# Gate projection reordered: the ga gate is built inside the finished x tile with its halves swapped, attention scratch moves to its own slot, and lane pacing is retuned

A Trainium2 kernel in Tile, reviewed for correctness before it was run.

## The reference

~~~python
import math
import jax, jax.numpy as jnp
from jax import lax
import numpy as np
D_MODEL = 2048
BATCH = 1
SEQ = 256
DEPTH = 1
SSM_WIDTH = D_MODEL // 2
SSM_GROUP = 16
SSM_GROUPS = SSM_WIDTH // SSM_GROUP
SSM_STATE = 64
DT_MIN = 0.001
DT_MAX = 0.1
ATTN_HEADS = 8
HEAD_DIM = 128
ATTN_WIDTH = ATTN_HEADS * HEAD_DIM
MOBA_BLOCK = 256
MOBA_TOPK = 3
Q_BLOCK = 128
REL_BUCKETS = 32
REL_MAX_DIST = 128
D_FF = 4 * D_MODEL
N_MOD = 6
EPS = 1e-6
NEG_INF = -1e30
IN_WIDTH = SSM_WIDTH + 3 * ATTN_WIDTH + 2 * D_MODEL
kernel_name = "hybrid_s5_moba_gated_block"
def rms_norm(x, g):
    x32 = x.astype(jnp.float32)
    y = x32 * lax.rsqrt(jnp.mean(x32 * x32, axis=-1, keepdims=True) + EPS)
    return (y * g.astype(jnp.float32)).astype(x.dtype)
def _ssm_combine(lhs, rhs):
    a_re1, a_im1, b_re1, b_im1 = lhs
    a_re2, a_im2, b_re2, b_im2 = rhs
    a_re = a_re2 * a_re1 - a_im2 * a_im1
    a_im = a_re2 * a_im1 + a_im2 * a_re1
    b_re = a_re2 * b_re1 - a_im2 * b_im1 + b_re2
    b_im = a_re2 * b_im1 + a_im2 * b_re1 + b_im2
    return (a_re, a_im, b_re, b_im)
def s5_branch(u, a_re, a_im, log_dt, b_re, b_im, c_re, c_im, d_skip, w_glu, b_glu):
    bsz, seq_len, _ = u.shape
    f32 = jnp.float32
    u32 = u.astype(f32).reshape(bsz, seq_len, SSM_GROUPS, SSM_GROUP)
    a_re = a_re.astype(f32)
    a_im = a_im.astype(f32)
    dt = jnp.exp(log_dt.astype(f32))[:, None]
    mag = jnp.exp(dt * a_re)
    abar_re = mag * jnp.cos(dt * a_im)
    abar_im = mag * jnp.sin(dt * a_im)
    den = a_re * a_re + a_im * a_im
    p_re = abar_re - 1.0
    f_re = (p_re * a_re + abar_im * a_im) / den
    f_im = (abar_im * a_re - p_re * a_im) / den
    b_re = b_re.astype(f32)
    b_im = b_im.astype(f32)
    bbar_re = f_re[..., None] * b_re - f_im[..., None] * b_im
    bbar_im = f_re[..., None] * b_im + f_im[..., None] * b_re
    bu_re = jnp.einsum('blgp,gnp->blgn', u32, bbar_re)
    bu_im = jnp.einsum('blgp,gnp->blgn', u32, bbar_im)
    a_seq_re = jnp.broadcast_to(abar_re, bu_re.shape)
    a_seq_im = jnp.broadcast_to(abar_im, bu_im.shape)
    _, _, s_re, s_im = lax.associative_scan(
        _ssm_combine, (a_seq_re, a_seq_im, bu_re, bu_im), axis=1)
    y = (jnp.einsum('blgn,gpn->blgp', s_re, c_re.astype(f32))
         - jnp.einsum('blgn,gpn->blgp', s_im, c_im.astype(f32)))
    y = y.reshape(bsz, seq_len, SSM_WIDTH) + d_skip.astype(f32) * u32.reshape(bsz, seq_len, SSM_WIDTH)
    y = jax.nn.gelu(y).astype(u.dtype)
    return y * jax.nn.sigmoid(y @ w_glu + b_glu)
def t5_bucket(rel):
    n = jnp.maximum(rel, 0)
    max_exact = REL_BUCKETS // 2
    nf = jnp.maximum(n, 1).astype(jnp.float32)
    large = max_exact + (jnp.log(nf / max_exact) / math.log(REL_MAX_DIST / max_exact)
                         * (REL_BUCKETS - max_exact)).astype(jnp.int32)
    large = jnp.minimum(large, REL_BUCKETS - 1)
    return jnp.where(n < max_exact, n, large)
def moba_attention(q, k, v, rel_bias):
    bsz, seq_len = q.shape[0], q.shape[1]
    n_blk = -(-seq_len // MOBA_BLOCK)
    pad = n_blk * MOBA_BLOCK - seq_len
    n_sel = min(MOBA_TOPK, n_blk - 1)
    q = q.transpose(0, 2, 1, 3)
    k = jnp.pad(k.transpose(0, 2, 1, 3), ((0, 0), (0, 0), (0, pad), (0, 0)))
    v = jnp.pad(v.transpose(0, 2, 1, 3), ((0, 0), (0, 0), (0, pad), (0, 0)))
    kb = k.reshape(bsz, ATTN_HEADS, n_blk, MOBA_BLOCK, HEAD_DIM)
    vb = v.reshape(bsz, ATTN_HEADS, n_blk, MOBA_BLOCK, HEAD_DIM)
    kmean = jnp.mean(kb.astype(jnp.float32), axis=3).astype(k.dtype)
    bias_table = rel_bias.T
    head_ix = jnp.arange(ATTN_HEADS)
    n_qblk = seq_len // Q_BLOCK
    scale = HEAD_DIM ** -0.5
    blk_off = jnp.arange(MOBA_BLOCK)
    def one_block(i):
        b = i // n_qblk
        q0 = (i % n_qblk) * Q_BLOCK
        own = q0 // MOBA_BLOCK
        qc = lax.dynamic_slice_in_dim(lax.dynamic_index_in_dim(q, b, 0, keepdims=False),
                                      q0, Q_BLOCK, axis=1)
        kb_b = lax.dynamic_index_in_dim(kb, b, 0, keepdims=False)
        vb_b = lax.dynamic_index_in_dim(vb, b, 0, keepdims=False)
        q_pos = q0 + jnp.arange(Q_BLOCK)
        k_own = lax.dynamic_index_in_dim(kb_b, own, 1, keepdims=False)
        v_own = lax.dynamic_index_in_dim(vb_b, own, 1, keepdims=False)
        rel_own = q_pos[:, None] - (own * MOBA_BLOCK + blk_off)[None, :]
        s_own = (jnp.einsum('hqd,hsd->hqs', qc, k_own).astype(jnp.float32) * scale
                 + bias_table[:, t5_bucket(rel_own)].astype(jnp.float32))
        s_own = jnp.where(rel_own[None] >= 0, s_own, NEG_INF)
        if n_sel == 0:
            p = jax.nn.softmax(s_own, axis=-1).astype(v.dtype)
            return jnp.einsum('hqs,hsd->hqd', p, v_own)
        gate = jnp.einsum('hqd,hnd->hqn', qc, kmean[b]).astype(jnp.float32)
        gate = jnp.where(jnp.arange(n_blk) < own, gate, NEG_INF)
        _, sel = lax.top_k(gate, n_sel)
        valid = jnp.arange(n_sel) < own
        kg = kb_b[head_ix[:, None, None], sel]
        vg = vb_b[head_ix[:, None, None], sel]
        rel_sel = q_pos[None, :, None, None] - (sel[..., None] * MOBA_BLOCK + blk_off)
        s_sel = (jnp.einsum('hqd,hqksd->hqks', qc, kg).astype(jnp.float32) * scale
                 + bias_table[head_ix[:, None, None, None], t5_bucket(rel_sel)].astype(jnp.float32))
        s_sel = jnp.where(valid[None, None, :, None], s_sel, NEG_INF)
        s = jnp.concatenate([s_sel.reshape(ATTN_HEADS, Q_BLOCK, n_sel * MOBA_BLOCK), s_own], axis=-1)
        p = jax.nn.softmax(s, axis=-1).astype(v.dtype)
        p_sel = p[..., :n_sel * MOBA_BLOCK].reshape(ATTN_HEADS, Q_BLOCK, n_sel, MOBA_BLOCK)
        return (jnp.einsum('hqks,hqksd->hqd', p_sel, vg)
                + jnp.einsum('hqs,hsd->hqd', p[..., n_sel * MOBA_BLOCK:], v_own))
    o = lax.map(one_block, jnp.arange(bsz * n_qblk))
    o = o.reshape(bsz, n_qblk, ATTN_HEADS, Q_BLOCK, HEAD_DIM).transpose(0, 1, 3, 2, 4)
    return o.reshape(bsz, seq_len, ATTN_WIDTH)
def setup_inputs(seed: int = 0) -> dict:
    key = jax.random.key(seed)
    ks = jax.random.split(key, 24)
    f32 = jnp.float32
    nrm = lambda k, shape, s: jax.random.normal(k, shape, f32) * s
    n_idx = jnp.arange(SSM_STATE, dtype=f32)
    a_re = -0.5 + nrm(ks[4], (DEPTH, SSM_GROUPS, SSM_STATE), 0.01)
    a_im = math.pi * n_idx + nrm(ks[5], (DEPTH, SSM_GROUPS, SSM_STATE), 0.01)
    log_dt = jax.random.uniform(ks[6], (DEPTH, SSM_GROUPS), f32,
                                math.log(DT_MIN), math.log(DT_MAX))
    return {
        "x": nrm(ks[0], (BATCH, SEQ, D_MODEL), 1.0),
        "c": nrm(ks[1], (BATCH, D_MODEL), 1.0),
        "rel_bias": nrm(ks[2], (REL_BUCKETS, ATTN_HEADS), 0.5),
        "w_ada": nrm(ks[3], (DEPTH, D_MODEL, N_MOD * D_MODEL), 0.5 * D_MODEL ** -0.5),
        "b_ada": nrm(ks[7], (DEPTH, N_MOD * D_MODEL), 0.02),
        "norm_mix_g": 1.0 + nrm(ks[8], (DEPTH, D_MODEL), 0.02),
        "w_in": nrm(ks[9], (DEPTH, D_MODEL, IN_WIDTH), D_MODEL ** -0.5),
        "ssm_a_re": a_re,
        "ssm_a_im": a_im,
        "ssm_log_dt": log_dt,
        "ssm_b_re": nrm(ks[10], (DEPTH, SSM_GROUPS, SSM_STATE, SSM_GROUP), (2 * SSM_GROUP) ** -0.5),
        "ssm_b_im": nrm(ks[11], (DEPTH, SSM_GROUPS, SSM_STATE, SSM_GROUP), (2 * SSM_GROUP) ** -0.5),
        "ssm_c_re": nrm(ks[12], (DEPTH, SSM_GROUPS, SSM_GROUP, SSM_STATE), (2 * SSM_STATE) ** -0.5),
        "ssm_c_im": nrm(ks[13], (DEPTH, SSM_GROUPS, SSM_GROUP, SSM_STATE), (2 * SSM_STATE) ** -0.5),
        "ssm_d": nrm(ks[14], (DEPTH, SSM_WIDTH), 1.0),
        "w_glu": nrm(ks[15], (DEPTH, SSM_WIDTH, SSM_WIDTH), SSM_WIDTH ** -0.5),
        "b_glu": nrm(ks[16], (DEPTH, SSM_WIDTH), 0.02),
        "w_proj_ssm": nrm(ks[17], (DEPTH, SSM_WIDTH, D_MODEL), SSM_WIDTH ** -0.5),
        "w_proj_attn": nrm(ks[18], (DEPTH, ATTN_WIDTH, D_MODEL), ATTN_WIDTH ** -0.5),
        "w_out": nrm(ks[19], (DEPTH, D_MODEL, D_MODEL), D_MODEL ** -0.5),
        "norm_mlp_g": 1.0 + nrm(ks[20], (DEPTH, D_MODEL), 0.02),
        "w_ff1": nrm(ks[21], (DEPTH, D_MODEL, D_FF), D_MODEL ** -0.5),
        "w_ff2": nrm(ks[22], (DEPTH, D_FF, D_MODEL), D_FF ** -0.5),
        "norm_final_g": 1.0 + nrm(ks[23], (D_MODEL,), 0.02),
    }
def reference(x, c, rel_bias, w_ada, b_ada, norm_mix_g, w_in, ssm_a_re, ssm_a_im, ssm_log_dt,
              ssm_b_re, ssm_b_im, ssm_c_re, ssm_c_im, ssm_d, w_glu, b_glu, w_proj_ssm,
              w_proj_attn, w_out, norm_mlp_g, w_ff1, w_ff2, norm_final_g):
    bsz, seq_len, _ = x.shape
    split_at = [SSM_WIDTH, SSM_WIDTH + ATTN_WIDTH, SSM_WIDTH + 2 * ATTN_WIDTH,
                SSM_WIDTH + 3 * ATTN_WIDTH, SSM_WIDTH + 3 * ATTN_WIDTH + D_MODEL]
    c_act = jax.nn.silu(c)
    for l in range(DEPTH):
        mod = c_act @ w_ada[l] + b_ada[l]
        sh1, sc1, g1, sh2, sc2, g2 = [m[:, None, :] for m in jnp.split(mod, N_MOD, axis=-1)]
        h = rms_norm(x, norm_mix_g[l]) * (1.0 + sc1) + sh1
        proj = h @ w_in[l]
        u, q, k, v, ga, gb = jnp.split(proj, split_at, axis=-1)
        y_ssm = s5_branch(u, ssm_a_re[l], ssm_a_im[l], ssm_log_dt[l], ssm_b_re[l], ssm_b_im[l],
                          ssm_c_re[l], ssm_c_im[l], ssm_d[l], w_glu[l], b_glu[l])
        shp = (bsz, seq_len, ATTN_HEADS, HEAD_DIM)
        y_att = moba_attention(q.reshape(shp), k.reshape(shp), v.reshape(shp), rel_bias)
        merged = (jax.nn.sigmoid(ga) * (y_ssm @ w_proj_ssm[l])
                  + jax.nn.sigmoid(gb) * (y_att @ w_proj_attn[l]))
        x = x + g1 * (merged @ w_out[l])
        h2 = rms_norm(x, norm_mlp_g[l]) * (1.0 + sc2) + sh2
        x = x + g2 * (jnp.square(jax.nn.relu(h2 @ w_ff1[l])) @ w_ff2[l])
    return rms_norm(x, norm_final_g)
_drawn_inputs = setup_inputs
def setup_inputs(seed=0):
    import zlib
    import numpy as np
    out = dict(_drawn_inputs(seed))
    spreads = {}
    factors = {'rel_bias': 3.412,
     'norm_mix_g': 8.0,
     'ssm_a_re': 64.0,
     'ssm_a_im': 64.0,
     'ssm_log_dt': 64.0,
     'ssm_b_re': 64.0,
     'ssm_b_im': 64.0,
     'ssm_c_re': 64.0,
     'ssm_c_im': 64.0,
     'w_glu': 2.732,
     'b_glu': 64.0,
     'norm_mlp_g': 6.184,
     'norm_final_g': 8.323}
    for name, (base, spread) in spreads.items():
        noise = np.random.default_rng([zlib.crc32(name.encode()), seed]).standard_normal(out[name].shape)
        drawn = base * np.exp(spread * noise) if base else spread * noise
        out[name] = __import__('jax').numpy.asarray(drawn.astype(out[name].dtype))
    for name, factor in factors.items():
        out[name] = (out[name] * factor).astype(out[name].dtype)
    return out
~~~

## The kernel before

This version passed the check below.

Parts that the change does not touch are left out, as marked.

~~~python
import math
from contextlib import ExitStack, nullcontext
import numpy as np
import concourse.bacc as bacc
import concourse.bass as bass
import concourse.tile as tile
from concourse import mybir
from concourse.bass_utils import run_bass_kernel_spmd as _run
from concourse.masks import make_identity
F32 = mybir.dt.float32
F32R = mybir.dt.float32r
I32 = mybir.dt.int32
AF = mybir.ActivationFunctionType
OP = mybir.AluOpType
AX = mybir.AxisListType
P = 128
S = 256
D = 2048
KT = D // P
DFF = 8192
H = 8
EPS = 1e-6
NEG = -1e30
MAGIC = 12582912.0
LOG2E = 1.4426950408889634
LN2H = 0.693145751953125
LN2L = math.log(2.0) - LN2H
INV2PI = 1.0 / (2.0 * math.pi)
PI1 = 6.28125
PI2 = float(np.float32(np.round((2 * math.pi - PI1) * 2.0 ** 20) / 2.0 ** 20))
PI3 = 2 * math.pi - PI1 - PI2
SIN2PI = 2.0 * math.pi * (1.0 - 2.0 ** -21)
GELU_A = math.sqrt(0.044715)
GELU_B = math.sqrt(2.0 / math.pi)
VL = 383
OFF = 300
HOT = 4000
OF1 = 3000
SR1 = .27
SR2 = 1.4
SC = 1.0
NS = 2
SL = 18
R1 = .92
R2 = .56
R3 = .0
R4 = .5
RS0 = .6
RS1 = .3
RS2 = .3
RS3 = .7
GR = (4, 6, 6)
RAT = 1.5
RSS = .43
RPA = .75
RWO = .6
RM = 1.05
NP = 4
TW = 3
TF = 3
def _bucket_onehot():
    d = np.arange(256)
    nf = np.maximum(d, 1).astype(np.float32)
    large = 16 + (np.log(nf / np.float32(16)) / np.float32(math.log(8.0)) * np.float32(16)).astype(np.int32)
    b = np.where(d < 16, d, np.minimum(large, 31))
    oh = np.zeros((32, VL), np.float32)
    oh[b, 255 - d] = 1.0
    return oh
class Kern:
    def __init__(self, ctx, tc, a, out):
        self.tc, self.nc, self.a, self.out = tc, tc.nc, a, out
        e = ctx.enter_context
        self.cp = e(tc.tile_pool(name="cp", bufs=1))
        self.big = e(tc.tile_pool(name="big", bufs=1))
        self.wp = e(tc.tile_pool(name="wp", bufs=3))
        self.ps = e(tc.tile_pool(name="ps", bufs=1, space=bass.MemoryType.PSUM))
        self.dr = e(tc.tile_pool(name="dr", bufs=1, space=bass.MemoryType.DRAM))
        self.lanes = {}
        self.early = True
        self.last = self.gate = self.hgate = self.agate = None
# ... lines 81 to 86 left out
    def bank(self, name):
        return self.ps.tile([P, 512], F32, name=name, tag="mm", bufs=5)
    def four(self, name):
        if self.turn is None:
            return [self.bank(f"{name}{b}") for b in range(4)]
        self.turn = not self.turn
        if self.turn:
            return [self.bank(f"{name}{b}") for b in range(4)]
        return [self.bank(f"{name}0")] + [self.aux(f"{name}{b}") for b in range(1, 4)]
    def aux(self, name):
        return self.ps.tile([P, 512], F32, name=name, tag="ax", bufs=3)
    def tmp(self, name):
        return self.bank(name) if self.early else self.aux(name)
    def slot(self, tag, shape, dt=F32, name=None):
        return self.big.tile(shape, dt, name=name or tag, tag=tag, bufs=1)
# ... lines 102 to 105 left out
    def idle(self, n):
        o = self.aux("unread")[:, 0:S]
        for _ in range(n):
            with self.after(self.adac):
                self.nc.tensor.matmul(o, self.whi[:, 0:P], self.whi[:, 0:S], start=True, stop=True)
    def lane(self, name, jobs, rate, credit=0.0):
        self.lanes[name] = [list(jobs), rate, credit]
    def pace(self, name, rate):
# ... lines 114 to 124 left out
    def load(self, src, kt, c0):
        w = self.wp.tile([P, 1024], F32, name="wraw", tag="wraw", bufs=7)
        if isinstance(kt, list):
            rows = src[kt[0] * P:(kt[0] + 2) * P, c0:c0 + 512].rearrange("(k p) c -> p k c", p=P)
            self.last = self.nc.sync.dma_start(w.rearrange("p (k c) -> p k c", k=2), rows)
        else:
            self.last = self.nc.sync.dma_start(w, src[kt * P:(kt + 1) * P, c0:c0 + 1024])
        return w
    def split(self, hi, lo, src):
        with self.after(self.hgate):
            h = self.nc.scalar.copy(hi, src)
        with self.after(self.gate):
            s = self.nc.vector.tensor_sub(lo, src, hi.bitcast(F32))
        self.done.append((s, h))
        return s
    def stream(self, src, kts, c0, homes=()):
        homes = list(homes)
        for kt in kts:
            with self.tc.high_priority(offset=OFF):
                w = self.load(src, kt, c0)
                if homes:
                    hi, lo = homes.pop(0)
                else:
                    hi = self.wp.tile([P, 1024], F32R, name="whi", tag="whi", bufs=4)
                    lo = self.wp.tile([P, 1024], F32R, name="wlo", tag="wlo", bufs=4)
                self.gate, self.hgate = self.gates.pop(0) if self.gates else (None, None)
                self.split(hi, lo, w)
                self.gate = self.hgate = None
            if not isinstance(kt, list):
                self.want(kt)
            yield kt, hi, lo
            self.step()
    def gemm_t(self, src, kts, c0, xh, xl, koff=0, mid={}, homes=()):
        nc = self.nc
        banks = self.four("pt")
        n = len(kts)
        for i, (kt, hi, lo) in enumerate(self.stream(src, kts, c0, homes)):
            kx = kt - koff
            if i in mid:
                mid[i]()
            for blk in range(8):
                o = banks[blk // 2][:, (blk % 2) * S:(blk % 2 + 1) * S]
# ... lines 167 to 171 left out
                if blk == 3:
                    self.mid = self.mm
            self.whi = hi
        return banks
    def gemm_d(self, src, kts, c0, x2):
        nc = self.nc
        banks = self.four("pd")
        pairs = self.pairs(list(kts))
        n = len(pairs)
        for i, (ks, hi, lo) in enumerate(self.stream(src, pairs, c0)):
            for blk in range(4):
                for k, kt in enumerate(ks):
# ... lines 184 to 188 left out
        return banks
    def gemm_n(self, src, kts, c0, xh, xl, koff=0, tail=1):
        nc = self.nc
        banks = self.four("pn")
        n = len(kts)
        held, prev = [], None
        for i, unit in enumerate(self.stream(src, kts, c0)):
            u = (i,) + unit
            held.append(u)
# ... lines 198 to 214 left out
    def ada_first(self, j, kt, done, home=None, gate=None):
# ... lines 216 to 218 left out
        def load(i):
            if home is None:
                w = st[i] = self.wp.tile([P, 1024], F32, name="wraw", tag="wraw", bufs=7)
            else:
                w = st[i] = home[i]
            with self.after(self.last):
                ld = nc.sync.dma_start(w, self.a["wan"][j, kt, i])
            if self.early or home is not None:
                self.last = ld
        def total(i):
# ... lines 229 to 237 left out
            if i == 1:
                acc = self.s4[:, 512 + P * n:640 + P * n]
                self.acopy = nc.scalar.copy(acc, p)
                st["acc"], st["last"] = acc, m
        def fold(gate=None):
# ... lines 243 to 247 left out
    def ada_job(self, vec, k0, n, done, ring=None):
        nc, v = self.nc, self.nc.vector
        pc = self.cp.tile([P, 2 * n], F32, name="pc", tag=f"pc{n}", bufs=3)
        st = {}
        def load(i):
            w = st[i] = ring.pop(0) if ring else self.wp.tile([P, 1024], F32, name="wraw", tag="wraw", bufs=7)
# ... lines 254 to 258 left out
        def total(i):
# ... lines 260 to 263 left out
            if i == 2 * n - 1:
                s = self.cp.tile([P, n], F32, name="pcs", tag=f"pcs{n}", bufs=2)
# ... lines 266 to 268 left out
    def shift_job(self, row, wb):
        nc, v = self.nc, self.nc.vector
        st = {}
        def load(i):
            w = st[i] = self.wp.tile([P, 1024], F32, name="wraw", tag="wraw", bufs=7)
# ... lines 274 to 283 left out
    def ada_wide(self, vec, k0, n, done, ring):
        nc, v = self.nc, self.nc.vector
        pc = self.cp.tile([P, n], F32, name="pw", tag=f"pw{n}", bufs=3)
# ... lines 287 to 308 left out
    def ringed(self, units, free):
# ... lines 310 to 327 left out
        return jobs
    def ada_bcast(self, cols, dst, gate=None):
        p = self.aux("adab")
        for i in range(4):
            with self.after(gate):
                self.nc.tensor.matmul(p[:, i * P:(i + 1) * P], cols[:, i:i + 1].to_broadcast([P, P]), self.ident,
                                      start=True, stop=True)
        self.nc.scalar.copy(dst, p)
    def col(self, name, n):
        return self.cp.tile([P, n], F32, name=name, tag=name)
# ... lines 338 to 366 left out
    def load_x(self):
        self.x = self.slot("X16", [P, 2, D], name="x")
        def piece(t, c):
            with self.after(None if self.early else self.last):
                self.nc.sync.dma_start(self.x[:, t, c], self.a["x"][0, t * P:(t + 1) * P, c])
        return [lambda t=t, c=c: piece(t, slice(c, c + 1024)) for c in (0, 1024) for t in range(2)]
    def rstd(self, ss, n, name):
        nc = self.nc
        v = self.cp.tile([P, n], F32, name=name + "v", tag=name + "v")
        s = self.cp.tile([P, n], F32, name=name + "s", tag=name + "s")
        t = self.cp.tile([P, n], F32, name=name + "t", tag=name + "t")
# ... lines 378 to 406 left out
    def make_h1(self, k0, A, B, n=2):
        nc = self.nc
        h = self.big.tile([P, 2, S], F32, name="htmp", tag="htmp", bufs=1)
# ... lines 410 to 414 left out
    def bias_prep(self):
# ... lines 416 to 418 left out
        vec = self.cp.tile([P, 3, H], F32, name="bvec", tag="bvec")
        rb = self.cp.tile([32, H], F32, name="rb", tag="rb")
# ... lines 421 to 428 left out
    def bias_write(self):
# ... lines 430 to 433 left out
        row = self.dr.tile([1, 3 * P * H], F32, name="scr1")
        nc.gpsimd.dma_start(row[0].rearrange("(c p h) -> p c h", p=P, h=H), vec)
        self.scr = self.dr.tile([32, 3 * P * H], F32, name="scr")
# ... lines 437 to 466 left out
    def ssm_params(self):
# ... lines 468 to 503 left out
        AB = self.col("AB", 128)
        A = AB.rearrange("p (c k j) -> p c k j", c=2, k=2)
# ... lines 506 to 575 left out
    def ssm_build1(self, part):
# ... lines 577 to 582 left out
        if part == 0:
            return self.cmul(c[:, 2], c[:, 3], self.fr, self.fi, c[:, 0], c[:, 1])
        elif part < 3:
            x = (c[:, 2], c[:, 3]) if part == 1 else (bp[:, 0, :, 3], bp[:, 1, :, 3])
            return self.cmul(bp[:, 0, :, 4 - part], bp[:, 1, :, 4 - part], *A1, *x)
        else:
            return self.cmul(bp[:, 0, :, 0:2], bp[:, 1, :, 0:2], *A2, bp[:, 0, :, 2:4], bp[:, 1, :, 2:4])
    def ssm_build2(self, i, b):
# ... lines 591 to 593 left out
        for k in range(8):
            for h in range(2):
                q = slice(64 * h, 64 * h + 64)
                nc.tensor.matmul(p[q, k * 64:(k + 1) * 64], self.VT[q, i, 8 * b + k, :], self.ident[q, q],
                                 start=True, stop=True)
        nc.scalar.copy(self.VT[:, i, 8 * b:8 * b + 8, :], p.rearrange("q (k n) -> q k n", n=64))
    def ssm_build3(self, part):
        c = self.cc
# ... lines 602 to 606 left out
    def ssm_build4(self):
# ... lines 608 to 613 left out
        def spread(b):
            nr = self.tt[:, b % 2].rearrange("p (i j s c) -> p i j s c", i=2, s=4, c=16)
            for i in range(2):
                nc.scalar.copy(nr[:, i], self.cmp[:, 2 + i, 8 * b:8 * b + 8, None, :].to_broadcast([P, 8, 4, 16]))
        def block(b):
            nr = self.tt[:, b % 2].rearrange("p (i j s c) -> p i j s c", i=2, s=4, c=16)
# ... lines 620 to 640 left out
    def ssm_builds(self):
        return ([self.bias_prep, self.ssm_load_bc] + [lambda: None] * 3 + [self.bias_write]
                + sum([self.parts(self.ssm_build1, i) for i in range(4)], []) + [self.ssm_cc]
                + sum([self.parts(self.ssm_build3, i) for i in (0, 1)], [])
                + [lambda i=i, b=b: self.ssm_build2(i, b) for i in range(2) for b in range(4)] + self.ssm_build4())
    def pairs(self, kts):
        return [kts[i:i + 2] for i in range(0, len(kts), 2)]
    def make_h(self, x, kts, A, B, gate=None, to=None):
        nc = self.nc
        self.h_lo = []
        ah, al = to or (self.ah, self.al)
        for ks in self.pairs(kts):
            p = self.tmp("trh")
# ... lines 654 to 658 left out
            h = self.big.tile([P, 2, S], F32, name="htmp", tag="htmp", bufs=1)
# ... lines 660 to 665 left out
            o = slice(ks[0], ks[-1] + 1)
            self.h_lo.append(self.split(ah[:, o, :], al[:, o, :], h[:, 0:len(ks), :]))
    def attn1(self, h):
        nc, v = self.nc, self.nc.vector
        s = self.asc[:, h % 2, 0:384]
        qT, kT = self.qk[:, 0, h, :], self.qk[:, 1, h, :]
        p = self.aux("sco")
# ... lines 673 to 677 left out
        st = self.cp.tile([P, 6], F32, name="ast", tag="ast", bufs=2)
# ... lines 679 to 685 left out
    def attn2(self, h):
        nc = self.nc
        s, pT = self.asc[:, h % 2, 0:384], self.asc[:, h % 2, 384:768]
        p2 = self.aux("ptr")
        for i in range(3):
            nc.tensor.transpose(p2[:, i * P:(i + 1) * P], s[:, i * P:(i + 1) * P], self.ident)
        nc.scalar.copy(pT, p2[:, 0:384])
    def attn3(self, h):
        nc = self.nc
        pT = self.asc[:, h % 2, 384:768]
        p3 = self.aux("pav")
        hs = slice(h * P, (h + 1) * P)
        nc.tensor.matmul(p3[:, 0:S], self.v[:, 0, hs], pT[:, 0:S], start=True, stop=True)
        nc.tensor.matmul(p3[:, P:S], self.v[:, 1, hs], pT[:, S:384], start=False, stop=True,
                         skip_group_check=True)
        nc.scalar.copy(self.yatt[:, h, :], p3[:, 0:S])
    def attn_jobs(self):
        def job(*fs):
# ... lines 704 to 723 left out
    def hop_out(self):
        self.yT = self.slot("S3", [P, 4, 8, 64], name="yT")
        self.hop(True, self.nc.gpsimd)
    def ssm_start(self):
        self.rw = self.slot("SV", [P, 4, 512], name="rw")
        self.sri = self.slot("S3", [P, 2, 2, 512], name="sri")
        self.tbl = self.slot("T", [P, 2, 2, 512], name="tbl")
        self.nc.vector.memset(self.sri.rearrange("p e i (j c) -> p (e i j) c", c=64)[:, :, 0:1], 0.0)
# ... lines 732 to 780 left out
    def ssm_ys(self, b):
        nc = self.nc
        p = self.aux("ys")
        for k in range(8):
            c = slice(k * 64, (k + 1) * 64)
            j = 4 * k + b
            for i in range(3):
                for h in range(2):
# ... lines 789 to 792 left out
                    else:
                        nc.tensor.matmul(p[q, c], self.RT[q, j, :], self.U2[q, b, c], start=False, stop=True)
        nc.scalar.copy(self.U2[:, b, :], p)
    def ssm_gelu(self):
        nc, v = self.nc, self.nc.vector
        for h in range(4):
            y = self.U2[:, h, :]
            t = self.big.tile([P, 512], F32, name="gt", tag="htmp", bufs=1)
# ... lines 801 to 806 left out
    def body(self):
        nc, a, v = self.nc, self.a, self.nc.vector
        with self.hot():
# ... lines 810 to 817 left out
            nc.scalar.activation(self.col("dum0", 1), self.eps, AF.Silu)
            x = self.x = self.slot("X16", [P, KT, S], name="xt")
            for i in range(4):
                nc.sync.dma_start(x[:, 4 * i:4 * i + 4, :], a["xt"][:, 4 * i:4 * i + 4, :])
            self.cz = self.tz0[:, 1536:2048].rearrange("p (k m) -> p k m", k=KT)
            nc.gpsimd.memset(self.cz, 0.0)
            nc.scalar.activation(rc, rc, AF.Silu)
# ... lines 825 to 830 left out
        self.consts()
        A1, B1 = self.col("A1", KT), self.col("B1", KT)
        A2, B2 = self.col("A2", KT), self.col("B2", KT)
        def fin_scale(vec, A, g, k0, n):
            s = slice(k0, k0 + n)
# ... lines 836 to 854 left out
        def totals(parts):
# ... lines 856 to 858 left out
            for units, fold, last in parts:
                fold(parts[1][2]())
        win = a["w_in"][0]
        with self.tc.high_priority(offset=OF1):
            self.norm1()
            a2 = self.slot("A2", [P, 2, KT, S], F32R, name="ah")
            self.ah, self.al = a2[:, 0], a2[:, 1]
            parts0 = modn(0)
            for units, fold, last in parts0:
# ... lines 868 to 880 left out
        def follow(kt):
            def f():
                with self.tc.high_priority(offset=OF1):
                    parts = modn(kt, homes[kt], (self.mid, self.mm))
                    for units, fold, last in parts:
                        for ld, tot in units:
                            ld()
                    self.scale1(kt, n=1)
                    totals(parts)
                    self.idle(8)
                    self.make_h1(kt, A1, B1, 1)
                    self.gates = [(None, self.acopy)] + ([(None, self.done[-1][1])] * 3 if kt == 3 else [])
            return f
        self.early = False
        self.qk = self.slot("S1", [P, 2, 8, S], name="qk")
        self.v = self.slot("SV", [P, 2, 1024], name="v")
        self.uT = self.slot("S3", [P, 4, 8, 64], name="uT")
        def qk_evac(i, banks, add):
            for b in range(4):
                d = self.qk[:, i, 2 * b:2 * b + 2, :]
                src = banks[b].rearrange("p (k s) -> p k s", s=S)
                if add:
                    v.tensor_add(d, d, src)
                else:
                    nc.scalar.copy(d, src)
        def v_evac(banks, add):
            for b in range(4):
                d = self.v[:, b // 2, (b % 2) * 512:(b % 2 + 1) * 512]
                if add:
                    v.tensor_add(d, d, banks[b])
                else:
                    nc.scalar.copy(d, banks[b])
        def u_evac(banks, add):
            for b in range(4):
                d = self.uT[:, :, 2 * b:2 * b + 2, :]
                src = banks[b].rearrange("p (k c s) -> p s k c", k=2, s=4)
                if add:
                    v.tensor_add(d, d, src)
                else:
                    nc.scalar.copy(d, src)
        gpart = {}
        def g_evac(banks, add):
            if add:
                self.ga = self.slot("X16", [P, KT, S], name="ga")
            else:
                gpart["p"] = self.slot("S4", [P, 8, S], name="gp")
            for b in range(4):
                s = slice(2 * b, 2 * b + 2)
                src = banks[b].rearrange("p (k s) -> p k s", s=S)
                if add:
                    v.tensor_add(self.ga[:, s, :], gpart["p"][:, s, :], src)
                else:
                    nc.scalar.copy(gpart["p"][:, s, :], src)
        g1t = {}
        def gcol(vec, ch, acc):
            s = self.cp.tile([P, 4], F32, name="gc", tag=f"gc{ch}", bufs=1)
            v.tensor_add(s, acc, self.bada[vec][:, 4 * ch:4 * ch + 4])
            return s
        def fin_g1(ch):
            def f(acc):
                g1t[ch] = gcol(2, ch, acc)
            return f
        def g1_row(ch):
            while ch not in g1t:
                self.lanes["ada"][0].pop(0)()
            if ch == 0:
                g1t["t"] = self.slot("S4", [P, D], name="g1b")
            self.ada_bcast(g1t[ch], g1t["t"][:, ch * 512:(ch + 1) * 512])
        late = self.ahead(mod2(0) + sum([self.ada_job(2, 4 * ch, 4, fin_g1(ch)) for ch in range(4)], [])
                          + mod2(1) + mod2(2) + mod2(3))
        def qkvu(which, g0, g1):
            kts = range(groups[g0][0], sum(groups[g1]))
            if which < 2:
                qk_evac(which, self.gemm_t(win, kts, 1024 + 1024 * which, self.ah, self.al), g0)
            elif which == 2:
                v_evac(self.gemm_n(win, kts, 3072, self.ah, self.al), g0)
            elif which == 4:
                g_evac(self.gemm_t(win, kts, 4096, self.ah, self.al), g0)
            else:
                u_evac(self.gemm_t(win, kts, 0, self.ah, self.al), g0)
        ready = [0, 2]
        def hjob(k0):
            def f():
                self.make_h1(k0, A1, B1)
                ready.append(k0)
                if k0 == 8:
                    self.lanes["ada"][1] = R2
                if k0 == 14:
                    self.lanes["ada"][1] = R3
                    self.lanes["ssm"][1] = SR2
            return f
        def want(kt):
            while kt // 2 >= len(ready):
                self.lanes["ada"][0].pop(0)()
        self.want = want
        nop = lambda: None
        units = []
        wide = [h[:, 2 * i:2 * i + 2, :].rearrange("p k c -> p (k c)") for h in (hv, hq) for i in range(2)]
        ring = wide * 3 + wide[2:4] * 6
        for k0 in range(4, KT, 2):
            units += mod1(k0, 2, ring) + [(None, hjob(k0))]
        free = {None: range(4)}
        free.update({i: (i + 4,) for i in range(8)})
        free.update({i: (i + 2,) for i in range(10, 22)})
        def drain(n):
            while len(ready) < n:
                self.lanes["ada"][0].pop(0)()
        self.drain = drain
        self.lane("second", [follow(kt) for kt in (1, 2, 3)], 1.0)
        self.lane("xr", [nop] * 3 + [lambda k0=k0: self.scale1(k0, self.done[-1][0]) for k0 in range(4, KT, 2)], .5)
        jobs = self.ringed(units, free)
        self.lane("ada", [nop] * 3 + jobs[0:1] + [nop] * 2 + jobs[1:] + late, R1)
        self.lane("ssm", [nop] * SL + self.ssm_builds(), 1.0)
        for u in ((0, 0, 0), (1, 0, 0), (2, 0, 0), (3, 0, 0), (4, 0, 1), (3, 1, 1), (2, 1, 1), (1, 1, 1), (0, 1, 2),
                  (4, 2, 2), (3, 2, 2)):
            qkvu(*u)
            if u == (4, 0, 1):
                self.lanes["ssm"][1] = SR1
        self.want = lambda kt: None
        self.hop_in()
        self.flush("ssm")
        self.lanes["ada"][1] = R4
        self.bias_load()
        qkvu(1, 2, 2)
        qkvu(2, 2, 2)
        ga = self.ga
        self.asc = ga[:, 8:14, :].rearrange("p k s -> p (k s)").rearrange("p (i n) -> p i n", i=2)
        self.yatt = self.slot("S5", [P, 8, S], name="yatt")
        gb = self.slot("S1", [P, KT, S], name="gb")
        tabs = {}
        def start():
            self.ssm_start()
            tabs[0] = self.ssm_table(0)
        def scan(b):
            self.ssm_scan(b)
        bgl = []
        for b in range(4):
            bgl += [lambda b=b: self.ssm_in(b, tabs), lambda b=b: scan(b)]
            if b:
                bgl.append(lambda b=b: self.ssm_ys(b - 1))
        bgl.append(lambda: self.ssm_ys(3))
        bgl.append(self.ssm_gelu)
        bgl.append(self.hop_out)
        self.lane("m", self.attn_jobs() + [start], RAT, 1.0)
        self.lanes["ada"][1] = RS0
        def to_ssm():
            self.flush("m")
            self.lane("m", bgl, RSS)
            self.lanes["ada"][1] = RS1
        for i in range(1, 4):
            if i == 3:
                self.lanes["ada"][1] = RS2
            dst, c0 = ((ga, 4096), (ga, 5120), (gb, 6144), (gb, 7168))[i]
            banks = self.gemm_t(win, range(KT), c0, self.ah, self.al, mid={8: to_ssm} if i == 1 else {})
            for b in range(4):
                nc.scalar.copy(dst[:, (i % 2) * 8 + 2 * b:(i % 2) * 8 + 2 * b + 2, :],
                               banks[b].rearrange("p (k s) -> p k s", s=S))
        self.flush("m")
        self.lanes["ada"][1] = RS3
        def sig(t, q):
            d = t[:, 4 * q:4 * q + 4, :].rearrange("p k s -> p (k s)")
            with self.after(self.done[-1][1]):
                nc.scalar.activation(d, d, AF.Sigmoid)
        self.lane("sig", [lambda t=t, q=q: sig(t, q) for t in (gb, ga) for q in range(4)], 1.0)
        yh = self.slot("SV", [P, 8, S], F32R, name="yh")
        yl = self.slot("T", [P, 8, S], F32R, name="yl")
        for k in range(4):
            self.split(yh[:, 2 * k:2 * k + 2], yl[:, 2 * k:2 * k + 2], self.yatt[:, 2 * k:2 * k + 2])
        def proj_attn(cg):
            banks = self.gemm_t(a["w_proj_attn"][0], range(8), cg * 1024, yh, yl)
            for b in range(4):
                d = gb[:, cg * 8 + 2 * b:cg * 8 + 2 * b + 2, :].rearrange("p k s -> p (k s)")
                v.tensor_mul(d, d, banks[b])
        proj_attn(0)
        self.lanes["ada"][1] = RPA
        yy = self.slot("VT", [P, 2, 8, S], F32R, name="yy")
        yT = self.yT.rearrange("p s k c -> p k s c")
        sc4 = lambda z: z.rearrange("p k (s c) -> p k s c", s=4)
        self.gate, self.hgate = self.done[-4]
        for k in range(4):
            self.split(sc4(yy[:, 0, 2 * k:2 * k + 2]), sc4(yy[:, 1, 2 * k:2 * k + 2]), yT[:, 2 * k:2 * k + 2])
        self.gate = self.hgate = None
        banks = self.gemm_t(a["w_glu"][0], range(8), 0, yy[:, 0], yy[:, 1])
        gg = self.slot("QT", [P, 2, 8, S], F32R, name="gg")
        sg = self.slot("S5", [P, 4, 2, S], name="sg")
        for b in range(4):
            t = sg[:, b]
            for k in range(2):
                nc.scalar.activation(t[:, k], banks[b][:, k * S:(k + 1) * S], AF.Sigmoid,
                                     bias=self.bglu[:, 2 * b + k:2 * b + k + 1])
            s = slice(2 * b, 2 * b + 2)
            v.tensor_mul(sc4(t), sc4(t), yT[:, s])
            self.split(gg[:, 0, s], gg[:, 1, s], t)
        proj_attn(1)
        m2 = self.slot("A2", [P, 2, KT, S], F32R, name="mh")
        mh, ml = m2[:, 0], m2[:, 1]
        for cg in range(2):
            banks = self.gemm_t(a["w_proj_ssm"][0], range(8), cg * 1024, gg[:, 0], gg[:, 1])
            for b in range(4):
                s = slice(cg * 8 + 2 * b, cg * 8 + 2 * b + 2)
                d = ga[:, s, :]
                dk = d.rearrange("p k (c s) -> p k s c", s=4)
                v.tensor_mul(dk, dk, banks[b].rearrange("p (k s c) -> p k s c", k=2, s=4))
                v.tensor_add(d, d, gb[:, s, :])
                self.split(mh[:, s], ml[:, s], d)
        self.lane("x", self.load_x(), .25, -.5)
        self.lane("g1", [lambda ch=ch: g1_row(ch) for ch in range(4)], .25)
        self.lanes["ada"][1] = RWO
        x1 = self.x
        xs = self.slot("S1", [P, 2, D], name="xs")
        sq = self.col("sq", 8)
        for cg in range(2):
            if cg:
                self.pin(nc.scalar.activation(self.col("dum1", 1), self.eps, AF.Sqrt))
                hp = self.slot("T", [P, 2, 4, S], F32R, name="hp")
                self.lane("hp", [lambda k0=k0: self.make_h(x1, range(k0, k0 + 2), A2, None, self.mm, (hp[:, 0], hp[:, 1]))
                                 for k0 in (0, 2)], .25)
                self.lane("pace", [lambda: self.pace("ada", .8)] + [nop] * 9 + [lambda: self.pace("ada", .2)], 1.0)
            banks = self.gemm_n(a["w_out"][0], range(KT), cg * 1024, mh, ml, tail=TW if cg else 1)
            self.flush("x", "g1")
            if cg:
                self.flush("hp")
            with self.hot():
                for b in range(4):
                    t, c = b // 2, slice(cg * 1024 + (b % 2) * 512, cg * 1024 + (b % 2) * 512 + 512)
                    tmp = xs[:, t, c]
                    self.pin(v.tensor_mul(tmp, banks[b], g1t["t"][:, c]))
                    self.pin(v.tensor_add(x1[:, t, c], x1[:, t, c], tmp))
                    nc.scalar.activation(tmp, x1[:, t, c], AF.Square,
                                         accum_out=sq[:, t * 4 + cg * 2 + b % 2:t * 4 + cg * 2 + b % 2 + 1])
        def scale2(c, act, gate):
            for t in range(2):
                o, i_ = xs[:, t, c * 512:(c + 1) * 512], x1[:, t, c * 512:(c + 1) * 512]
                if t and act:
                    nc.scalar.activation(o, i_, AF.Copy, scale=rs2[:, t:t + 1])
                else:
                    with self.after(gate):
                        last = v.tensor_scalar(o, i_, rs2[:, t:t + 1], None, op0=OP.mult)
            return last
        with self.hot():
            ss2 = self.col("ss2", 2)
            self.pin(v.reduce_sum(ss2, sq.rearrange("p (t c) -> p t c", t=2), axis=AX.X))
            rs2 = self.rstd(ss2, 2, "r2")
            a2 = self.slot("A2", [P, 2, KT, S], F32R, name="h2h")
            self.ah, self.al = a2[:, 0], a2[:, 1]
            s0 = scale2(0, 0, None)
            s1 = scale2(1, 0, s0)
# ... lines 1128 to 1136 left out
        def h_second():
            with self.hot():
                p = self.aux("rrow")
                for t in range(2):
                    with self.after(self.mm):
                        nc.tensor.matmul(p[:, t * P:(t + 1) * P], rs2[:, t:t + 1].to_broadcast([P, P]), self.ident,
                                         start=True, stop=True)
                nc.scalar.copy(self.R, p[:, 0:S])
                self.make_h(xs, range(4, 8), A2, B2, self.mm)
                hs["h1"] = self.agate = self.h_lo[-1]
                self.gates += [self.done[-1]] * 2
        g2b = self.slot("S3", [P, D], name="g2b")
        g2d = self.dr.tile([1, D], F32, name="g2d")
        def fin_g2(ch):
# ... lines 1151 to 1159 left out
        def square(g, f, t, b):
            last = self.done[-1][1]
            for k in range(2):
                q = t[:, b, k * S:(k + 1) * S]
                if g:
                    q = t[:, b] if k == 0 else None
                if q is not None:
                    with self.after(last):
                        nc.scalar.activation(q, q, AF.Relu, bias=0.0 if g else wb[:, 2 * b + k:2 * b + k + 1])
            nc.scalar.activation(t[:, b], t[:, b], AF.Square)
            self.split(f[:, 0, 2 * b:2 * b + 2].rearrange("p k s -> p (k s)"),
                       f[:, 1, 2 * b:2 * b + 2].rearrange("p k s -> p (k s)"), t[:, b])
        self.lane("act", [], 1.0)
        def ff1(g, k0=0, part=None):
            f = self.slot(("VT", "QT")[(1 - g if g < 2 else g) % 2], [P, 2, 8, S], F32R, name="ff")
            ffs[g] = f
            t = part if part is not None else self.slot(("T", "SV")[g % 2], [P, 4, 512], name="fr")
            for h in range(2):
                banks = self.gemm_d(w1, range(k0, KT), g * 1024 + 512 * h, a2)
                for b in range(4):
                    q = t[:, 2 * h + b // 2, (b % 2) * S:(b % 2 + 1) * S]
                    if part is not None:
                        v.tensor_add(q, q, banks[b][:, 0:S])
                        v.tensor_add(q, q, banks[b][:, S:2 * S])
                    else:
                        nc.scalar.copy(q, banks[b][:, S:2 * S])
                        v.tensor_add(q, q, banks[b][:, 0:S])
                self.flush("act")
                self.lane("act", [nop, nop] + [lambda b=b: square(g, f, t, b) for b in (2 * h, 2 * h + 1)], 1.0)
        fq = self.col("fq", 8)
        def final(t):
# ... lines 1191 to 1202 left out
        def ff2(g):
            if g == 7:
                self.flush("act")
            f = ffs.pop(g)
            for cg in range(2):
                banks = self.gemm_n(w2, range(8 * g, 8 * g + 8), cg * 1024, f[:, 0], f[:, 1], koff=8 * g,
                                    tail=TF if g == 7 and cg else 1)
                for b in range(4):
                    t, c = b // 2, slice(cg * 1024 + (b % 2) * 512, cg * 1024 + (b % 2) * 512 + 512)
                    d = acc[:, t, c]
                    if g == 1:
                        nc.scalar.copy(d, banks[b])
                    elif g < 7:
                        v.tensor_add(d, d, banks[b])
                        if g == 6:
                            v.tensor_mul(d, d, g2b[:, c])
                            v.tensor_add(x1[:, t, c], x1[:, t, c], d)
                    else:
                        with self.hot():
                            v.tensor_mul(d, banks[b], g2b[:, c])
                            v.tensor_add(x1[:, t, c], x1[:, t, c], d)
                            nc.scalar.activation(d, x1[:, t, c], AF.Square,
                                                 accum_out=fq[:, t * 4 + cg * 2 + b % 2:t * 4 + cg * 2 + b % 2 + 1])
                        if cg == 0:
                            v.tensor_mul(x1[:, t, c], x1[:, t, c], gfb[:, c])
                        elif b % 2:
                            final(t)
        parts = []
        self.lanes["ada"][1] = 0.0
        for g in range(NP):
            part = self.slot(("S4", "T", "SV", "S5")[g], [P, 4, 512], name="part")
            if g:
                banks = self.gemm_t(w1, range(0, 8), g * 1024, self.ah, self.al)
            else:
                wh, wl = [self.slot(n, [P, 4, 1024], F32R, name="wf") for n in ("VT", "QT")]
                banks = self.gemm_t(w1, range(0, 4), 0, hp[:, 0], hp[:, 1], mid={2: h_first, 3: h_second},
                                    homes=[(wh[:, k, :], wl[:, k, :]) for k in range(4)])
            for b in range(4):
                if g:
                    nc.scalar.copy(part[:, b, :], banks[b])
                else:
                    with self.after(hs["h0"]):
# ... lines 1245 to 1255 left out
        self.flush()
        self.lane("shift", self.ahead(self.shift_job(b2r, wb)), .34)
        for c in (2, 3):
            self.make_h(xs, range(4 * c, 4 * c + 4), A2, B2)
        self.lane("ada", late2, 0.3)
        acc = None
        self.turn = False
# ... lines 1263 to 1280 left out
_INS = ["x", "c", "rel_bias", "w_in", "w_glu", "w_proj_ssm", "w_proj_attn", "w_out", "w_ff1", "w_ff2", "norm_final_g"]
def _layouts(i):
# ... lines 1283 to 1289 left out
    c = [f("ssm_c_" + s).reshape(32, 2, 16, 64).transpose(1, 3, 0, 2).reshape(P, 32, 16) for s in ("re", "im")]
    return {"xt": f("x").T.reshape(KT, P, S).transpose(1, 0, 2), "wat": f("w_ada").T,
            "cols": np.concatenate(cols).T, "spar": np.concatenate(spar).T,
            "ccol": f("c").reshape(KT, P).T,
            "wan": np.stack([f("w_ada")[:, j * D:j * D + 512].reshape(2, 8, P, 4, P).transpose(3, 0, 2, 1, 4)
                             .reshape(4, 2, P, 1024) for j in (0, 1)]),
            "w1t": f("w_ff1")[0:512, 0:1024].T.reshape(4, 2, P, 512).transpose(0, 2, 1, 3).reshape(4, P, 1024),
            "bt": np.stack(b, 1), "ct": np.stack(c, 1)}
def kernel(**inputs):
# ... lines 1299 to 1303 left out
    for name, arr in host.items():
        arrays[f"in_{name}_dram"] = arr
        aps[name] = nc.dram_tensor(f"in_{name}_dram", arr.shape, mybir.dt.from_np(arr.dtype),
                                   kind="ExternalInput").ap()
    out = nc.dram_tensor("out_0_dram", (1, S, D), F32, kind="ExternalOutput").ap()
# ... lines 1309 to 1313 left out
~~~

## The change

The 5120-column half of the ga gate gets an early pass over the first four contraction tiles, so the tensor engine has more work while the later modulated inputs are still being prepared. Its partial sum goes into the first eight rows of the transposed x tile, which are free once those rows have been turned into h; the 4096-column half later fills rows 8 to 15. Because ga now occupies those rows, the attention scratch `asc` moves to slot S3, and the sigmoid order and the merge indices follow the swapped halves. `SL` and `R1` are adjusted for the four extra stream steps.

~~~diff
--- before.py
+++ after.py
@@ -39,10 +39,10 @@
 SR1 = .27
 SR2 = 1.4
 SC = 1.0
 NS = 2
-SL = 18
-R1 = .92
+SL = 21
+R1 = .76
 R2 = .56
 R3 = .0
 R4 = .5
 RS0 = .6
@@ -919,19 +919,26 @@
                 else:
                     nc.scalar.copy(d, src)
         gpart = {}
         def g_evac(banks, add):
-            if add:
-                self.ga = self.slot("X16", [P, KT, S], name="ga")
-            else:
+            if not add:
                 gpart["p"] = self.slot("S4", [P, 8, S], name="gp")
             for b in range(4):
                 s = slice(2 * b, 2 * b + 2)
                 src = banks[b].rearrange("p (k s) -> p k s", s=S)
                 if add:
-                    v.tensor_add(self.ga[:, s, :], gpart["p"][:, s, :], src)
+                    v.tensor_add(self.ga[:, 8 + 2 * b:10 + 2 * b, :], gpart["p"][:, s, :], src)
                 else:
                     nc.scalar.copy(gpart["p"][:, s, :], src)
+        def g2_evac(banks, add):
+            self.drain(4)
+            for b in range(4):
+                d = self.ga[:, 2 * b:2 * b + 2, :]
+                src = banks[b].rearrange("p (k s) -> p k s", s=S)
+                if add:
+                    v.tensor_add(d, d, src)
+                else:
+                    nc.scalar.copy(d, src)
         g1t = {}
         def gcol(vec, ch, acc):
             s = self.cp.tile([P, 4], F32, name="gc", tag=f"gc{ch}", bufs=1)
             v.tensor_add(s, acc, self.bada[vec][:, 4 * ch:4 * ch + 4])
@@ -947,16 +954,18 @@
                 g1t["t"] = self.slot("S4", [P, D], name="g1b")
             self.ada_bcast(g1t[ch], g1t["t"][:, ch * 512:(ch + 1) * 512])
         late = self.ahead(mod2(0) + sum([self.ada_job(2, 4 * ch, 4, fin_g1(ch)) for ch in range(4)], [])
                           + mod2(1) + mod2(2) + mod2(3))
-        def qkvu(which, g0, g1):
+        def qkvu(which, g0, g1, mid={}):
             kts = range(groups[g0][0], sum(groups[g1]))
             if which < 2:
                 qk_evac(which, self.gemm_t(win, kts, 1024 + 1024 * which, self.ah, self.al), g0)
             elif which == 2:
                 v_evac(self.gemm_n(win, kts, 3072, self.ah, self.al), g0)
             elif which == 4:
                 g_evac(self.gemm_t(win, kts, 4096, self.ah, self.al), g0)
+            elif which == 5:
+                g2_evac(self.gemm_t(win, kts, 5120, self.ah, self.al, mid=mid), g0)
             else:
                 u_evac(self.gemm_t(win, kts, 0, self.ah, self.al), g0)
         ready = [0, 2]
         def hjob(k0):
@@ -985,14 +994,15 @@
         def drain(n):
             while len(ready) < n:
                 self.lanes["ada"][0].pop(0)()
         self.drain = drain
+        self.ga = self.x
         self.lane("second", [follow(kt) for kt in (1, 2, 3)], 1.0)
         self.lane("xr", [nop] * 3 + [lambda k0=k0: self.scale1(k0, self.done[-1][0]) for k0 in range(4, KT, 2)], .5)
         jobs = self.ringed(units, free)
         self.lane("ada", [nop] * 3 + jobs[0:1] + [nop] * 2 + jobs[1:] + late, R1)
         self.lane("ssm", [nop] * SL + self.ssm_builds(), 1.0)
-        for u in ((0, 0, 0), (1, 0, 0), (2, 0, 0), (3, 0, 0), (4, 0, 1), (3, 1, 1), (2, 1, 1), (1, 1, 1), (0, 1, 2),
+        for u in ((0, 0, 0), (1, 0, 0), (2, 0, 0), (3, 0, 0), (5, 0, 0), (4, 0, 1), (3, 1, 1), (2, 1, 1), (1, 1, 1), (0, 1, 2),
                   (4, 2, 2), (3, 2, 2)):
             qkvu(*u)
             if u == (4, 0, 1):
                 self.lanes["ssm"][1] = SR1
@@ -1003,9 +1013,9 @@
         self.bias_load()
         qkvu(1, 2, 2)
         qkvu(2, 2, 2)
         ga = self.ga
-        self.asc = ga[:, 8:14, :].rearrange("p k s -> p (k s)").rearrange("p (i n) -> p i n", i=2)
+        self.asc = self.slot("S3", [P, 2, 768], name="asc")
         self.yatt = self.slot("S5", [P, 8, S], name="yatt")
         gb = self.slot("S1", [P, KT, S], name="gb")
         tabs = {}
         def start():
@@ -1026,23 +1036,23 @@
         def to_ssm():
             self.flush("m")
             self.lane("m", bgl, RSS)
             self.lanes["ada"][1] = RS1
-        for i in range(1, 4):
-            if i == 3:
+        qkvu(5, 1, 2, {8: to_ssm})
+        for i in range(2):
+            if i:
                 self.lanes["ada"][1] = RS2
-            dst, c0 = ((ga, 4096), (ga, 5120), (gb, 6144), (gb, 7168))[i]
-            banks = self.gemm_t(win, range(KT), c0, self.ah, self.al, mid={8: to_ssm} if i == 1 else {})
+            banks = self.gemm_t(win, range(KT), 6144 + 1024 * i, self.ah, self.al)
             for b in range(4):
-                nc.scalar.copy(dst[:, (i % 2) * 8 + 2 * b:(i % 2) * 8 + 2 * b + 2, :],
+                nc.scalar.copy(gb[:, i * 8 + 2 * b:i * 8 + 2 * b + 2, :],
                                banks[b].rearrange("p (k s) -> p k s", s=S))
         self.flush("m")
         self.lanes["ada"][1] = RS3
         def sig(t, q):
             d = t[:, 4 * q:4 * q + 4, :].rearrange("p k s -> p (k s)")
             with self.after(self.done[-1][1]):
                 nc.scalar.activation(d, d, AF.Sigmoid)
-        self.lane("sig", [lambda t=t, q=q: sig(t, q) for t in (gb, ga) for q in range(4)], 1.0)
+        self.lane("sig", [lambda t=t, q=q: sig(t, q) for t, q in [(gb, q) for q in range(4)] + [(ga, q) for q in (2, 3, 0, 1)]], 1.0)
         yh = self.slot("SV", [P, 8, S], F32R, name="yh")
         yl = self.slot("T", [P, 8, S], F32R, name="yl")
         for k in range(4):
             self.split(yh[:, 2 * k:2 * k + 2], yl[:, 2 * k:2 * k + 2], self.yatt[:, 2 * k:2 * k + 2])
@@ -1077,9 +1087,9 @@
         for cg in range(2):
             banks = self.gemm_t(a["w_proj_ssm"][0], range(8), cg * 1024, gg[:, 0], gg[:, 1])
             for b in range(4):
                 s = slice(cg * 8 + 2 * b, cg * 8 + 2 * b + 2)
-                d = ga[:, s, :]
+                d = ga[:, 8 - 8 * cg + 2 * b:10 - 8 * cg + 2 * b, :]
                 dk = d.rearrange("p k (c s) -> p k s c", s=4)
                 v.tensor_mul(dk, dk, banks[b].rearrange("p (k s c) -> p k s c", k=2, s=4))
                 v.tensor_add(d, d, gb[:, s, :])
                 self.split(mh[:, s], ml[:, s], d)
~~~

## The check

The check is the build for the chip, then a run in the instruction-level simulator with its race detector on. The run must end, and the outputs must be finite and agree with the reference within bounds. The ways it can end:

A. it passes
B. a data race: two accesses to the same memory (SBUF, PSUM or DRAM) that nothing orders, a PSUM bank conflict among them
C. a semaphore race: a wait that different increments can meet, or an increment or clear that is not ordered with a wait and can change what the wait sees
D. deadlock or hang: instructions wait on each other for ever, whether the build finds the cycle, the simulator stops, or the run times out
E. NaN or inf turns up in an output or on the way
F. wrong values: finite, but they differ from the reference by more than the check allows
G. a read of memory that was never written or still holds another tile's data, or an access out of bounds
H. the build refuses the kernel: no space, an operand or instruction that the hardware rules do not allow, or a check of the builder such as low-precision accumulation
I. the chip stops the program with an error

## The review, before the run

**x tile reused as ga (`self.ga = self.x`).** `xt` and the old `ga` are both F32 `[P, KT, S]`, so shape and dtype match. Keeping one handle means Tile orders writes against earlier reads by access history.
- Rows 0 to 7 are first overwritten in `g2_evac` after unit (5,0,0), at step 20. `self.drain(4)` pops "ada" jobs until `ready` holds 0, 2, 4, 6, so `make_h1` for k0 = 4 and 6 precedes the write in code.
- Rows 1 to 3 come from `follow` in lane "second" (rate 1.0), finished in the first gemm.
- Lane "xr" has three nops and six `scale1` jobs at 0.5, so it ends near step 18. No late `scale1` can rescale gate data.
- Rows 8 to 15 are written in (4,2,2), whose `want(15)` needs eight entries in `ready`, so k0 = 14 is done.
- `load_x` rebinds `self.x` much later; the local `ga` keeps the old handle, and the new X16 tile waits for its last reader.

**Every ga element written before it is read.** (5,0,0) covers kts 0–3 by copy and (5,1,2) covers 4–15 by add. (4,0,1) covers 0–9 into `gp`, and (4,2,2) adds 10–15 into rows 8 to 15. Each half sums all 16 tiles once.

**Swapped halves.** For cg = 0, `ga[:, 8 - 8 * cg + 2 * b:...]` reads rows 8 to 15, the 4096 columns. For cg = 1 it reads rows 0 to 7, the 5120 columns. The sigmoid list covers all eight pieces of gb and ga once, and its eight jobs at rate 1.0 fit the eight steps of `proj_attn(0)`. The gb loop still maps 6144 and 7168 to rows 0–7 and 8–15.

**Callback.** (5,1,2) has 12 trips, so `mid` index 8 is reached and `to_ssm` runs. Afterwards 4 + 32 = 36 steps at `RSS` .43 give 15 jobs against 14 in `bgl`; `flush("m")` backs this up.

**asc in S3.** It takes 6 KiB in a slot already 8 KiB wide. `uT` is last read by `hop_in`, before `asc` is created. `sri` takes S3 in `start`, queued after all attention jobs, so the order is uT, asc, sri, yT. `attn1` to `attn3` use the same `[.., 2, 768]` view.

This is the place that deserves least trust. `bias_load` is not shown and runs just before. If its tile sat in S3, the first `asc` write would wait for a tile that attention still has to read, and the build would report a slot deadlock. T also looks free in that window, so S3 is not forced.

**PSUM.** The new unit uses `four` with `turn` None: four of five "mm" banks, as for its neighbours. `drain` runs while they are held, but `want` already pops the same jobs mid-stream. All added dependencies point to earlier code, so no cycle follows.

**Pacing.** At `R1` .76 plus about one drained job, `hjob(8)` lands near step 27, and kt = 8 is wanted at step 29. The remaining 15 jobs at .56 end near step 53, before kt = 10 at step 55. The SSM builds keep about the same lag behind the borrowed weight buffers. The late ada lane loses roughly one job over the gb loops. `mod2(0)` and the g1 jobs keep ample room. By estimate, the `mod2(1)` results for `h_second` still arrive several jobs early; some of those lines are hidden.

**Numerics and operands.** Only the fp32 summation split of one gate half changes. Each new vector add has one PSUM input, and no GpSimd instruction is added on PSUM.

Chances: A 0.80, B 0.02, C 0.01, D 0.06, E 0.01, F 0.05, G 0.03, H 0.01, I 0.01.

Forecast: A

## The result

The version passed the check.

## An earlier try

An earlier version of this change deadlocked:

~~~text
DeadlockException: Deadlock detected!
Tile rw_3951 (needed by I-4090, InstTensorTensor from kernel.py::757) is waiting for a slot of tag 'SV' of pool 'big' (bufs=1); all of that tag's slots are held by v_315.
Tile tbl_3953 (needed by I-3955, InstTensorTensor from kernel.py::735) is waiting for a slot of tag 'T' of pool 'big' (bufs=1); all of that tag's slots are held by tz_3180.
Tile asc_3506 (needed by I-3546, InstTensorScalarPtr from kernel.py::676) is waiting for a slot of tag 'S4' of pool 'big' (bufs=1); all of that tag's slots are held by u2_3147.
Tile gb_3508 (needed by I-4850, InstTensorCopy from kernel.py::1046) is waiting for a slot of tag 'S1' of pool 'big' (bufs=1); all of that tag's slots are held by qk_314.
Tile pt1_4855 (needed by I-4870, InstMatmult from kernel.py::169) is waiting for a slot of tag 'mm' of pool 'ps' (bufs=5); all of that tag's slots are held by pt0_4134, pt0_4854, pt1_4135, pt2_4136, pt3_4137.
Tile whi_5038 (needed by I-5040, InstTensorCopy from kernel.py::135) is waiting for a slot of tag 'whi' (without tag= or offset=, a tile's tag is its name) of pool 'wp' (bufs=4); all of that tag's slots are held by whi_4860, whi_4937, whi_4967, whi_4997.
[cut]
~~~

From that version to this one:

~~~diff
--- before.py
+++ after.py
@@ -1008,19 +1008,19 @@
                 self.lanes["ssm"][1] = SR1
         self.want = lambda kt: None
         self.hop_in()
         self.flush("ssm")
         self.lanes["ada"][1] = R4
         self.bias_load()
         qkvu(1, 2, 2)
         qkvu(2, 2, 2)
         ga = self.ga
-        self.asc = self.slot("S4", [P, 2, 768], name="asc")
+        self.asc = self.slot("S3", [P, 2, 768], name="asc")
         self.yatt = self.slot("S5", [P, 8, S], name="yatt")
         gb = self.slot("S1", [P, KT, S], name="gb")
         tabs = {}
         def start():
             self.ssm_start()
             tabs[0] = self.ssm_table(0)
         def scan(b):
             self.ssm_scan(b)
         bgl = []
~~~

## Which parts matter

Each of these was run through the same check:

- the change without its part at lines 43 to 44 (from `SL = 18`) of the kernel before: passed the check

## Why

**The attention scratch slot decides most.** The earlier try differs from this version in one word: `self.asc = self.slot("S4", ...)` against `"S3"`. The first deadlocked while being built and the second passed.

In the earlier try the holder `u2_3147` comes before the waiter `asc_3506` in code order. By its name it is most likely the `self.U2` tile, whose creation is not printed. `U2` still has uses ahead: `ssm_ys` does `nc.scalar.copy(self.U2[:, b, :], p)` and `ssm_gelu` takes `y = self.U2[:, h, :]`. Both are in `bgl`, which is queued after the attention jobs and `start`.

`start` creates `rw` in SV through `ssm_start`, and the message has `rw_3951`, first written at line 757 among the lines left out, waiting for the earlier `v_315`. `attn3` must still read that tile, through `self.v[:, 0, hs]`, and `attn3` needs `asc`. So `asc` waited for a tile whose last readers sit behind work that itself waits for `asc`. The link from `rw` to the `U2` readers runs partly through lines left out, and the message is cut.

S3 has no such loop. The order of its printed tiles up to `yT` is `uT`, `asc`, `sri`, `yT`. `uT` is last written by `u_evac` before `self.hop_in()`, and no printed line uses it after that call. `asc` is created later. `sri` is written in `ssm_start`, which `self.attn_jobs() + [start]` places after every attention job. As far as the printed lines show, each tile's last use precedes the next one's first write.

Leaving `asc` in `ga[:, 8:14, :]` would have been a different slip. Those rows now hold the 4096 half from unit (4,2,2), written before attention, so the scores would have overwritten gates: wrong values, not run.

**The x tile as ga.** `self.ga = self.x` keeps one tile, so Tile's access history orders gate writes after earlier reads. That only helps if the reads come first in the code.
- Rows 0 to 7 are written at step 20. `self.drain(4)` pops "ada" jobs until `ready` has four entries, so `make_h1` for 4 and 6 comes first.
- The `scale1` jobs need nine slots at rate .5 and end near step 18.
- Rows 8 to 15 are written in (4,2,2). `want(15)` loops while `7 >= len(ready)`, so k0 = 14 is already done.

Without the drain, a slower lane could let a gate partial sum replace x before h is made. The accesses would be ordered but the values wrong. This was not run, and how many jobs `drain` really pops is not shown.

**Halves and sums.** (5,0,0) copies tiles 0 to 3 and (5,1,2) adds 4 to 15 for the 5120 columns. `gp` holds 0 to 9 and (4,2,2) adds 10 to 15 for the 4096 columns. The merge reads `ga[:, 8 - 8 * cg + 2 * b:...]`, which is rows 8 to 15 for `cg` 0. Leaving the old `ga[:, s, :]` would have paired each half with the wrong columns: wrong values, not run.

**Callback and banks.** (5,1,2) has 12 trips, so `mid` index 8 fires. `make_h` takes its bank from `self.tmp`, which is an "ax" bank once `self.early = False`. If the partly hidden `make_h1` does the same, draining while four of the five "mm" banks are held asks for no further "mm" bank.

**Pacing.** The change with `SL = 18` and `R1 = .92` kept also passed. The two constants are therefore not needed for correctness here.

The evidence does not settle how far the output lies inside the bound, nor whether the new order is faster.

## On a chip

The pass says nothing about whether the earlier 5120-column work or the new rates save time on a chip; nothing shown measures it. It also leaves open how close the chip's sigmoid comes to the simulator's: the Trainium skill, "ScalarE: Activation LUTs", describes it as a table-driven piecewise cubic with a 40 ULP budget.

## The review in hindsight

The forecast was right. The deciding step was "so the order is uT, asc, sri, yT", together with the row-by-row check that `drain(4)` and `want(15)` put `make_h1` before the gate writes. The review also named the slot of `asc` as the place deserving least trust, and the earlier try failed at exactly that point.

One statement was wrong: "T also looks free in that window, so S3 is not forced." The deadlock message lists tag T as held by `tz_3180`, numbered before `asc_3506`, with `tbl_3953` waiting for it. The printed lines show no such tile, so T should have been called unknown. The worry about `bias_load` sitting in S3 did not come true.

The retuned `SL` and `R1`, which the long pacing estimate weighed, turned out not to decide the result, since the version with the old values passed too.

## What to carry to other kernels

When a scratch tile moves to another single-buffer slot, list that slot's tiles in code order and find the last use of the tile already there. If that use depends on work that needs the scratch, the build deadlocks. Check in the same way that the slot's next tile is first written after the last use of the scratch. When a finished input tile is reused for results, check row by row that the code issues the last read before the first overwrite, because Tile orders conflicting accesses in the order in which the code wrote them.
